# A change to a kernel

A Trainium2 kernel in raw Bass. Each change is traced through the code before it is run; then its result is given, and at the end why.

## The inputs

From the reference program:

~~~python
D_MODEL = 1024
BATCH = 1
SEQ = 512
DEPTH = 1
HEAD_DIM = 64
SB_HEADS = 8
SB_WIDTH = SB_HEADS * HEAD_DIM
RW_HEADS = 8
RW_WIDTH = RW_HEADS * HEAD_DIM
DECAY_LORA = 64
ICLR_LORA = 64
GATE_LORA = 160
N_BRANCHES = 2
SHIFT_WIDTH = 3 * RW_WIDTH + DECAY_LORA + ICLR_LORA + GATE_LORA
IN_COLS = 3 * SB_WIDTH + SHIFT_WIDTH + N_BRANCHES * D_MODEL
N_GROUPS = 4
EXPERTS_PER_GROUP = 8
N_EXPERTS = N_GROUPS * EXPERTS_PER_GROUP
TOP_K_IN_GROUP = 2
D_EXPERT = 512
Q_BLOCK = 128
NORM_EPS = 1e-6
GN_EPS = 64e-5
L2_EPS = 1e-12
kernel_name = 'hybrid_stickbreak_rwkv7_hmoe_block'
_drawn_inputs = setup_inputs
def setup_inputs(seed: int = 0) -> dict:
    key = jax.random.key(seed)
    ks = jax.random.split(key, 32)
    f32 = jnp.float32
    L = DEPTH
    def nrm(k, shape, scale):
        return jax.random.normal(k, shape, f32) * scale
    return {
        'x': nrm(ks[0], (BATCH, SEQ, D_MODEL), 1.0),
        'c': nrm(ks[1], (BATCH, D_MODEL), 1.0),
        'w_mod': nrm(ks[2], (L, D_MODEL, 6 * D_MODEL), 0.5 * D_MODEL ** -0.5),
        'b_mod': nrm(ks[3], (L, 6 * D_MODEL), 0.01),
        'norm_gains': 1.0 + nrm(ks[4], (L, 4, D_MODEL), 0.02),
        'w_in': nrm(ks[5], (L, D_MODEL, IN_COLS), D_MODEL ** -0.5),
        'gate_bias': nrm(ks[6], (L, N_BRANCHES * D_MODEL), 0.01),
        'shift_mu': jax.random.uniform(ks[7], (L, SHIFT_WIDTH), f32),
        'w0': nrm(ks[8], (L, RW_WIDTH), 0.5),
        'w_decay_up': nrm(ks[9], (L, DECAY_LORA, RW_WIDTH), 0.5 * DECAY_LORA ** -0.5),
        'a0': nrm(ks[10], (L, RW_WIDTH), 0.1),
        'w_iclr_up': nrm(ks[11], (L, ICLR_LORA, RW_WIDTH), ICLR_LORA ** -0.5),
        'w_gate_up': nrm(ks[12], (L, GATE_LORA, RW_WIDTH), GATE_LORA ** -0.5),
        'k_k': 0.85 + nrm(ks[13], (L, RW_WIDTH), 0.05),
        'k_a': 1.0 + nrm(ks[14], (L, RW_WIDTH), 0.05),
        'r_k': nrm(ks[15], (L, RW_HEADS, HEAD_DIM), 0.1),
        'lnx_w': 1.0 + nrm(ks[16], (L, RW_WIDTH), 0.02),
        'lnx_b': nrm(ks[17], (L, RW_WIDTH), 0.01),
        'w_o_sb': nrm(ks[18], (L, SB_WIDTH, D_MODEL), SB_WIDTH ** -0.5),
        'w_o_rw': nrm(ks[19], (L, RW_WIDTH, D_MODEL), RW_WIDTH ** -0.5),
        'w_out': nrm(ks[20], (L, D_MODEL, D_MODEL), D_MODEL ** -0.5),
        'w_group': nrm(ks[21], (L, D_MODEL, N_GROUPS), D_MODEL ** -0.5),
        'w_router': nrm(ks[22], (L, D_MODEL, N_EXPERTS), D_MODEL ** -0.5),
        'w_up1': nrm(ks[23], (L, N_EXPERTS, D_MODEL, D_EXPERT), D_MODEL ** -0.5),
        'w_up3': nrm(ks[24], (L, N_EXPERTS, D_MODEL, D_EXPERT), D_MODEL ** -0.5),
        'w_down': nrm(ks[25], (L, N_EXPERTS, D_EXPERT, D_MODEL), D_EXPERT ** -0.5),
    }
def setup_inputs(seed=0):
    import zlib
    import numpy as np
    out = dict(_drawn_inputs(seed))
    spreads = {}
    factors = {'gate_bias': 7.372, 'k_k': 4.407, 'lnx_w': 3.122, 'lnx_b': 8.0}
    for name, (base, spread) in spreads.items():
        noise = np.random.default_rng([zlib.crc32(name.encode()), seed]).standard_normal(out[name].shape)
        drawn = base * np.exp(spread * noise) if base else spread * noise
        out[name] = __import__('jax').numpy.asarray(drawn.astype(out[name].dtype))
    for name, factor in factors.items():
        out[name] = (out[name] * factor).astype(out[name].dtype)
    return out
~~~

## The kernel

This version passes the check below. Parts that the changes do not touch are left out, as marked.

~~~python
from contextlib import ExitStack
import numpy as np
import concourse.bass as bass
from concourse import mybir
F32 = mybir.dt.float32
F32R = mybir.dt.float32r
I32 = mybir.dt.int32
ALU = mybir.AluOpType
ACT = mybir.ActivationFunctionType
AX = mybir.AxisListType.X
P = 128
T = 512
D = 1024
KD = D // P
NT = T // P
# ... lines 16 to 21 left out
E = 32
EG = 8
NG = 4
CAP = 64
NSET = 3
LOOPED = 30
MAXO = 18
LAST = LOOPED + MAXO
MAXB = LAST + E - LOOPED
# ... lines 31 to 91 left out
def build(nc, x, c, w_mod, b_mod, gains, w_in, gate_bias, shift_mu, w0, w_decay_up, a0, w_iclr_up, w_gate_up,
# ... lines 93 to 95 left out
    with ctx:
# ... lines 97 to 105 left out
        with (nc.sbuf_tensor("results", [P, D], F32R) as yo, nc.sbuf_tensor("key_rows", [P, 2, T], F32) as key_rows,
              nc.sbuf_tensor("key_diagonals", [P, 2, NT, P], F32) as key_diag):
            pass
        with nc.sbuf_tensor("h2_tiles", [P, 2, D], F32) as h2tok:
            pass
        h_lo_first = sb("h_lower_first", [P, 6, T], F32R)
        with (nc.sbuf_tensor("w_upper", [P, 3, KD, P], F32R) as w_hi, nc.sbuf_tensor("h_lower_last", [P, 2, T], F32R) as h_lo_last,
              nc.sbuf_tensor("w_lower1", [P, 4096], F32R) as w_lo1, nc.sbuf_tensor("w_lower2", [P, 4096], F32R) as w_lo2,
              nc.sbuf_tensor("between0", [P, 6 * 2048], F32), nc.sbuf_tensor("wo1_lower", [P, KD, T], F32R) as wo1_lower,
              nc.sbuf_tensor("between1", [P, 7 * 2048], F32), nc.sbuf_tensor("h_upper", [P, KD, T], F32R) as h_hi):
            pass
        with nc.sbuf_tensor("m_lower", [P, KD, T], F32R) as m_lower:
            pass
        with (nc.sbuf_tensor("over0", [P, 4096], F32), nc.sbuf_tensor("wo0_lower", [P, KD, 512], F32R) as wo0_lower,
              nc.sbuf_tensor("over1", [P, 4096 + 1024], F32), nc.sbuf_tensor("m_upper0", [P, 2, 512], F32R) as m_upper0,
              nc.sbuf_tensor("beside_rows", [P, 2048], F32), nc.sbuf_tensor("m_upper2", [P, 4, 512], F32R) as m_upper2,
              nc.sbuf_tensor("over2", [P, 6 * 2048], F32), nc.sbuf_tensor("wo0_upper0", [P, 4, 512], F32R) as wo0_upper0,
              nc.sbuf_tensor("over3", [P, 2048], F32), nc.sbuf_tensor("wo0_upper1", [P, 4, 512], F32R) as wo0_upper1,
              nc.sbuf_tensor("over4", [P, 2048], F32), nc.sbuf_tensor("m_upper1", [P, 2, 512], F32R) as m_upper1,
              nc.sbuf_tensor("over5", [P, 3072], F32), nc.sbuf_tensor("wo1_upper", [P, KD, 512], F32R) as wo1_upper):
            pass
        with (nc.sbuf_tensor("on0", [P, 3 * 4096 + 2048], F32), nc.sbuf_tensor("orw_upper0", [P, 2, D], F32R) as orw_upper0,
              nc.sbuf_tensor("on1", [P, 6 * 2048], F32), nc.sbuf_tensor("orw_upper1", [P, 2, D], F32R) as orw_upper1,
              nc.sbuf_tensor("on2", [P, 2048], F32), nc.sbuf_tensor("y_lower", [P, FT, T], F32R) as y_lo,
              nc.sbuf_tensor("on3", [P, 3 * 2048], F32), nc.sbuf_tensor("orw_lower1", [P, 2, D], F32R) as orw_lower1):
            pass
        ring = sb("ring", [P, 3, 4096])
        with nc.sbuf_tensor("under_gates", [P, 2 * 2048], F32), nc.sbuf_tensor("gate_upper", [P, 2, KD, P], F32R) as gate_hi:
            pass
        with nc.sbuf_tensor("below", [P, 10 * 2048], F32), nc.sbuf_tensor("sp_parts", [P, 4, ZW], F32R) as sp_parts:
            pass
        with nc.sbuf_tensor("under_back", [P, 12 * 2048 + 512], F32), nc.sbuf_tensor("back", [P, NSET, T], F32R) as back:
# ... lines 138 to 142 left out
        with nc.sbuf_tensor("h_lower_kept", [P, 2, T], F32R) as h_kept:
# ... lines 144 to 150 left out
        rt = sb("rt", [P, 2048 // 4])
# ... lines 152 to 154 left out
        nblk_i = sb("nblk_i", [1, 24], I32)
        ps = ctx.enter_context(nc.psum_tensor("ps", [P, 8, 512], F32))
        psf = ps[:, :, :].rearrange("p b n -> p (b n)")
        def K(name):
            a, w = CONST[name]
            return cst[:, a:a + w]
        def V(name, i=None, n=1):
            a, w = PAR[name]
            return par[:, a:a + w] if i is None else par[:, a + i:a + i + n]
        def S(i, n=1):
            return arena[:, i:i + n, :].rearrange("p a b -> p (a b)")
# ... lines 166 to 180 left out
        AR = S(s_AR, 2).rearrange("p (f c a t) -> p f c a t", f=FT, c=NCH, a=2)
# ... lines 182 to 190 left out
        rows = S(s_rows, 2).rearrange("p (m n) -> p m n", m=4)
# ... lines 192 to 217 left out
        hrow = [S(14, 1)[:, 512 * u:512 * u + 512] for u in range(NSET)]
        hgT = S(12, 1)[:, 0:512].rearrange("p (k s) -> p k s", k=KD)
# ... lines 220 to 223 left out
        key, w_slot, w_now, std2 = route2[:, 0:2 * NT], route2[:, 8:8 + MAXB], route2[:, 64:64 + NSET], route2[:, 72:72 + NT]
# ... lines 225 to 237 left out
            return ps[:, FIN_BANK[t]:FIN_BANK[t] + 2, :]
        def up_pair(u, k):
            if u == 0:
                return ring[:, 0:2, 512 * k:512 * k + 512]
            q, o = k // 4, 512 * (k % 4)
            first, step = ((8, 2), (0, 15))[u - 1]
            return arena[:, first + q:first + q + step + 1:step, o:o + 512]
# ... lines 245 to 251 stand in the diff
        silp_ready, mod_done, wr_in = sem("silp_ready"), sem("mod_done"), sem("wr_in")
        prow_zero, rows_in, rows_turned = sem("prow_zero"), sem("rows_in"), sem("rows_turned")
        consts_in, params_in, lora_in, x_in = sem("consts_in"), sem("params_in"), sem("lora_in"), sem("x_in")
        ring_in = [sem(f"place{i}_in") for i in range(7)]
        dve_chunk = sem("dve_chunk")
        act_link, dve_link = sem("act_link"), sem("dve_link")
        acc_ready, modcol_done, modcol_ready = sem("acc_ready"), sem("modcol_done"), sem("modcol_ready")
# ... lines 259 to 289 left out
        modc_turned, rows_moved = sem("modc_turned"), sem("rows_moved")
        register_pass = sem("register_pass")
        y_done, rstd1, x1_ready, rstd2, x1T_done, x1T_evac = (sem(n) for n in (
            "y_done", "rstd1", "x1_ready", "rstd2", "x1T_done", "x1T_evac"))
        half_squared = sem("half_squared")
        h2_moved, table_ready = sem("h2_moved"), sem("table_ready")
        logit_done, gsum_ready, oh_ready, rank_done, factor_ready, table_done, route_ready = (sem(n) for n in (
# ... lines 297 to 299 left out
        zeroed, idx_link = sem("zeroed"), sem("idx_link")
        w_now_ready, back_step = sem("w_now_ready"), sem("back_step")
        back_done, back_added, yo_upper, x1_back = (sem(n) for n in (
            "back_done", "back_added", "yo_upper", "x1_back"))
        hg_done, hg_ready, up_done, sil_ready, hid_ready, ht_done, ht_ready, down_done, yo_ready = (sem(n) for n in (
# ... lines 305 to 307 left out
        BACK_BANK, FIN_BANK = (4, 6, 4, 6), (4, 6, 0, 2)
# ... lines 309 to 340 left out
        before = {}
# ... lines 342 to 367 left out
        def ring_place(n):
            if slot_of[n] >= 5:
                return S({5: 6, 6: 11}[slot_of[n]], 2)
            at = {3: 4096, 4: 4096 + 2048}.get(slot_of[n], 4096 * slot_of[n])
# ... lines 372 to 420 left out
        def _(sp):
            sp.wait_ge(params_in, 16 * N_SMALL)
            for n, (name, src, width, sl) in enumerate(chunk_table):
# ... lines 424 to 440 left out
                if name == "WO0":
                    sp.wait_ge(sb_gated, KD)
                    sp.wait_ge(rows_moved, 16)
                    for m in range(4):
                        if m in (0, 3):
                            sp.dma_start(rows[:, 0, :] if m == 0 else row_out, mod_dram[m, :].partition_broadcast(P)).then_inc(rows_moved, 16)
                        else:
                            sp.dma_start(V(("SH1", "A1")[m - 1]), mod_dram[m, :].rearrange("(p k) -> p k", k=KD)).then_inc(rows_moved, 16)
# ... lines 449 to 463 left out
            load_first(1, 1)
            sp.wait_ge(y_done, 2 * NT)
            load_expert(sp, 0, 0, 0)
            load_expert(sp, 0, 1, 0)
            load_expert(sp, 1, 1, 1)
            sp.wait_ge(x1_ready, 2 * NT)
# ... lines 470 to 476 stand in the diff
                    sp.wait_ge(up_half, NSET * it + (u + 1))
                    load_expert(sp, u, 0, NSET * it + (NSET + u))
                    sp.wait_ge(up_done, NSET * it + (u + 1))
                    load_expert(sp, u, 1, NSET * it + (NSET + u))
                    sp.wait_ge(down_done, NSET * it + (u + 1))
                    load_expert(sp, u, 2, NSET * it + (NSET + u))
            sp.wait_ge(route_ready, 1)
            n_over = sp.value_load(nblk_i[0:1, 1:2], min_val=0, max_val=MAXO // NSET)
            with sp.If(n_over > 0):
                with sp.Fori(0, n_over) as it:
                    for u in range(NSET):
                        e = sp.value_load(nblk_i[0:1, bass.ds(NSET * it + 2 + u, 1)], min_val=0, max_val=E - 1)
                        sp.wait_ge(up_half, NSET * it + (LOOPED + u + 1 - NSET))
                        load_expert(sp, u, 0, e)
                        sp.wait_ge(up_done, NSET * it + (LOOPED + u + 1 - NSET))
                        load_expert(sp, u, 1, e)
                        sp.wait_ge(down_done, NSET * it + (LOOPED + u + 1 - NSET))
# ... lines 494 to 497 left out
            again = sp.value_load(nblk_i[0:1, 20:21], min_val=LOOPED // NSET - 1, max_val=(LOOPED + MAXO) // NSET - 1)
            for u in range(E - LOOPED):
                sp.wait_ge(up_half, NSET * again + (u + 1))
                sp.sem_inc(register_pass, 1)
                load_expert(sp, u, 0, LOOPED + u)
                sp.wait_ge(up_done, NSET * again + (u + 1))
                sp.sem_inc(register_pass, 1)
                load_expert(sp, u, 1, LOOPED + u)
                sp.wait_ge(down_done, NSET * again + (u + 1))
                sp.sem_inc(register_pass, 1)
                load_expert(sp, u, 2, LOOPED + u)
            sp.wait_ge(up_done, NSET * again + NSET)
            sp.sem_inc(register_pass, 1)
            for t in range(NT):
                sp.dma_start(x1_stored[t], h2_dram[P * t:P * t + P, :]).then_inc(h2_moved, 16)
# ... lines 513 to 520 left out
        def _(pool):
# ... lines 522 to 562 left out
                nc.gpsimd.tensor_tensor(orw_lo[k], whole_k, orw_hi[k].bitcast(F32), ALU.subtract).then_inc(w_split, 1)
            def output_weight_lower(half, k):
                pool.wait_ge(w_rounded, W_ROUNDED + KD * half + k + 1)
                nc.gpsimd.tensor_tensor(wo_lo[half][k], chunk(("WO1", "WO0")[half], KD)[:, k, :], wo_hi[half][k].bitcast(F32), ALU.subtract).then_inc(w_split, 1)
            for k in range(KD):
                output_weight_lower(0, k)
            for k in range(KD):
# ... lines 570 to 577 stand in the diff
                    out=hrow[u], out_offset=None, in_=h2_dram.rearrange("t (j n) -> (t j) n", j=2),
# ... lines 579 to 592 stand in the diff
                    nc.gpsimd.tensor_copy(idx_now[:, u:u + 1], idx_i[:, bass.ds(NSET * it + (NSET + u), 1)]).then_inc(idx_link, 1)
                    pool.wait_ge(idx_link, NSET * it + (u + 1))
                    pool.sem_inc(register_pass, 1)
                    gather_rows(u, idx_now[:, u:u + 1])
                    pool.wait_ge(yo_ready, NSET * it + (u + 1))
                    nc.gpsimd.tensor_copy(w_now[:, u:u + 1], w_slot[:, bass.ds(NSET * it + (NSET + u), 1)]).then_inc(w_now_ready, 1)
            for u in range(E - LOOPED):
                pool.wait_ge(hg_done, NSET * again + (u + 1))
                pool.sem_inc(register_pass, 1)
                gather_rows(u, idx_i[:, LAST + u:LAST + u + 1])
            pool.wait_ge(h2_moved, 2 * 16 * NT)
# ... lines 604 to 610 left out
        def _(act):
            links = [0]
            def link(ins):
                links[0] += 1
                ins.then_inc(act_link, 1)
                act.wait_ge(act_link, links[0])
# ... lines 617 to 643 left out
            A(V("rs", 8, 4), V("ss", 0, 4), ACT.Exp, scale=-0.5).then_inc(rstd0, 1)
            act.wait_ge(mod_done, 1)
            def weight_upper(n):
# ... lines 647 to 650 left out
                A(upper(n), chunk(name, KD)[:, ks, cols], ACT.Copy).then_inc(w_rounded, 1)
            weight_upper(0)
            weight_upper(1)
            for k in range(KD):
# ... lines 655 to 657 left out
                if k % 2 == 0:
                    act.wait_ge(xT_done, k + 1)
                    A(h_first[:, k, :], ps[:, X_BANK[k], :], ACT.Identity, scale=V("A1", k), bias=V("SH1", k)).then_inc(xT_even, 1)
# ... lines 661 to 663 left out
                A(h_hi[:, k, :], h_first[:, k, :], ACT.Copy).then_inc(h_rounded, 1)
# ... lines 665 to 780 left out
            for n in range(5 * FT):
                w_out_of_psum(n)
                if n % FT == FT - 1:
                    output_evac(n // FT + 3)
                    if n // FT < 3:
                        at = slice(2 * (n // FT), 2 * (n // FT) + 2)
# ... lines 787 to 800 left out
            for b in range(4):
                act.wait_ge(hp_done, 2 * (b // 2) + 2)
                for f0 in range(2):
                    first = 4 * (b // 2) + (b + f0) % 2
# ... lines 805 to 815 left out
            def gate_evac(n):
                act.wait_ge(mix_done, 2 * KD + n + 1)
                A(gates_rw[:, n, :], ps[:, 2 + n % 2, :], ACT.Sigmoid, bias=V("gb", KD + n)).then_inc(gr_evac, 1)
            for cc in range(NCH):
# ... lines 820 to 822 left out
                A(SAs[:, cc % 2, :].rearrange("p (g b v) -> p g b v", b=2, v=HD),
                  ps[:, 4:6, 256:384].rearrange("p b (g v) -> p g b v", v=HD), ACT.Copy).then_inc(sa_evac, 1)
                act.wait_ge(yc_done, cc + 1)
                for a in (0, HD):
                    A(S4(s_y)[a:a + HD, :, C * cc:C * cc + C],
                      ps[HD - a:2 * HD - a, 7 if cc % 2 else 0, 0:256].rearrange("p (f t) -> p f t", f=FT),
                      ACT.Copy).then_inc(yc_evac, 1)
# ... lines 830 to 839 left out
            for f in range(FT):
# ... lines 841 to 843 left out
                A(norm, norm, ACT.Exp, scale=-0.5).then_inc(gn_rstd, 1)
            for f in range(FT):
                act.wait_ge(yrw_ready, f + 1)
                A(y_hi[f], S4(s_y)[:, f, :], ACT.Copy).then_inc(h_rounded, 1)
# ... lines 848 to 850 left out
            def output_weight_upper(half, k):
                A(wo_hi[half][k], chunk(("WO1", "WO0")[half], KD)[:, k, :], ACT.Copy).then_inc(w_rounded, 1)
            arrived(act, "WO1")
            for k in range(KD):
                output_weight_upper(0, k)
                act.wait_ge(merged_ready, k + 1)
                A(m_hi[k], merged[:, k, :], ACT.Copy).then_inc(h_rounded, 1)
# ... lines 858 to 862 left out
            for t in range(NT):
                act.wait_ge(y_done, t + 1)
                link(A(squares[:, 0:512], ps[:, t, :], ACT.Square, accum_out=V("ss", t)))
                A(V("ss", t), V("ss", t), ACT.Identity, scale=1.0 / D, bias=eps_rms).then_inc(half_squared, 1)
            for t in range(NT):
# ... lines 868 to 871 left out
                A(V("rs", 4 + t), V("ss", 4 + t), ACT.Exp, scale=-0.5).then_inc(rstd1, 1)
                act.wait_ge(x1_ready, 2 * t + 2)
                if t == NT - 1:
                    act.wait_ge(x1T_done, NT + 1)
                    A(x1T[:, t % 2, 0:4, :], ps[:, 2, :].rearrange("p (k t) -> p k t", k=4), ACT.Copy).then_inc(x1T_evac, 1)
                link(A(squares, x1[:, t, :], ACT.Square, accum_out=V("ss", 8 + t)))
                link(A(V("ss", 8 + t), V("ss", 8 + t), ACT.Ln, scale=1.0 / D, bias=eps_rms))
                A(V("rs", 8 + t), V("ss", 8 + t), ACT.Exp, scale=-0.5).then_inc(rstd2, 1)
                if t < NT - 1:
                    act.wait_ge(x1T_done, t + 1)
                    A(x1T[:, t % 2, :, :], psf[:, 1024 * (t % 2):1024 * (t % 2) + D].rearrange("p (k t) -> p k t", k=KD),
                      ACT.Copy).then_inc(x1T_evac, 1)
                act.wait_ge(rstd2, t + 1)
                if t >= 2:
                    act.wait_ge(h2_moved, 16 * t)
                link(A(halves_of(h2tok[:, t % 2, :]), by_halves(x1[:, t, :]), ACT.Copy, scale=V("rs", 8 + t)))
                act.dma_start(h2_dram[P * t:P * t + P, :], h2tok[:, t % 2, :]).then_inc(h2_moved, 16)
            act.wait_ge(oh_ready, 2)
            A(rt[:, 16:32], rt[:, 0:16], ACT.Exp)
# ... lines 891 to 900 stand in the diff
                if final:
                    nc.scalar.preload_act_table_set("natural_log_exp_and_others")
                if loaded is not None:
                    act.wait_ge(w_now_ready, loaded)
                act.wait_ge(down_done, blocks)
                for a, h in ((0, 0), (HD, 512)):
                    last = A(yo[a:a + HD, h:h + 512], ps[a:a + HD, DOWN_BANK, :], ACT.Copy, scale=weight[a:a + HD, :])
                    if final or a:
                        last.then_inc(yo_upper, 1)
# ... lines 910 to 915 stand in the diff
            expert_act(NSET * again + (NSET + 1), w_slot[:, LAST:LAST + 1])
            expert_act(NSET * again + (NSET + 2), w_slot[:, LAST + 1:LAST + 2], final=True)
            act.wait_ge(h2_moved, 2 * 16 * NT)
            for t in range(NT):
                if t < 2:
                    A(row_order(x1_rows[t]), in_row_order(x1_stored[t]), ACT.Copy, scale=std2[:, t:t + 1]).then_inc(x1_ready, 1)
# ... lines 922 to 926 left out
                A(V("rs", 12 + t), V("ss", 12 + t), ACT.Exp, scale=-0.5).then_inc(fin_rstd, 1)
        @block.vector
        def _(dve):
            links = [0]
            def link(ins):
                links[0] += 1
                ins.then_inc(dve_link, 1)
                dve.wait_ge(dve_link, links[0])
            TT, TS, STT, CP = (nc.vector.tensor_tensor, nc.vector.tensor_scalar, nc.vector.scalar_tensor_tensor,
# ... lines 936 to 943 left out
            def mod_rows_out(j):
                dve.wait_ge(mod_done, j + 1)
                row, half = EARLY[j] // 2, EARLY[j] % 2
                CP(acc_e[:, row, 512 * half:512 * half + 512], ps[:, 5 + j % 2, :]).then_inc(acc_ready, 1)
# ... lines 948 to 967 left out
            for t in range(NT):
                TS(xn[:, t, :], xin[:, t, :], V("rs", 8 + t), None, ALU.mult).then_inc(xn_ready, 1)
# ... lines 970 to 972 left out
            CP(par[:, PAR["bmod"][0]:PAR["bmod"][0] + 3 * KD], ps[:, 7, 2 * P:2 * P + 3 * KD]).then_inc(par_ready, 1)
            mod_rows_out(1)
            dve.wait_ge(par_ready, 1)
            def modulation_columns(half):
                at = 4 * half
# ... lines 978 to 980 left out
                STT(V("A1", at, 4), V("A1", at, 4), 1.0, V("g0", at, 4), ALU.add, ALU.mult).then_inc(modcol_ready, 1)
            def odd_rows(half):
                dve.wait_ge(modcol_ready, half + 1)
                for k in (4 * half + 1, 4 * half + 3):
                    dve.wait_ge(xT_done, k + 1)
                    TS(h_first[:, k, :], ps[:, X_BANK[k], :], V("A1", k), V("SH1", k), ALU.mult, ALU.add).then_inc(xT_odd, 1)
# ... lines 987 to 1022 left out
                    ins = nc.vector.tensor_tensor_scan(S4(s_cum)[:, f, sl], K("ones")[:, 0:C], S4(s_sig)[:, f, sl], 0.0,
                                                       ALU.mult, ALU.add)
# ... lines 1025 to 1188 left out
            dve.wait_ge(rows_moved, 80)
# ... lines 1190 to 1197 left out
            io = K("iota64").rearrange("p (o n) -> p o n", o=1)
            o1 = lambda a: a.rearrange("p (t o) -> p t o", o=1)
            R = rview
            ohg, tmg = R(144, 16, 4), R(160, 16, 4)
            gmax, i_g, m1, m2, i1, i2 = (o1(rt[:, a:a + 4]) for a in (40, 44, 48, 52, 56, 60))
            ml, tme, oh1, oh2, oh = (R(a, 128, 4) for a in (176, 304, 432, 560, 688))
# ... lines 1204 to 1206 left out
            def choose(t0):
# ... lines 1208 to 1228 left out
                TT(of(oh), of(oh1), of(oh2), ALU.add).then_inc(oh_ready, 1)
            for t in range(NT):
# ... lines 1231 to 1239 left out
                STT(x1[:, t, 512:1024], y_late[:, t, :], V("rs", 4 + t), x1[:, t, 512:1024], ALU.mult, ALU.add).then_inc(x1_ready, 1)
                STT(x1[:, t, 0:512], y, V("rs", 4 + t), x1[:, t, 0:512], ALU.mult, ALU.add).then_inc(x1_ready, 1)
            dve.wait_ge(x1T_done, NT)
            CP(x1T[:, (NT - 1) % 2, 4:KD, :], ps[:, 3, :].rearrange("p (k t) -> p k t", k=4)).then_inc(x1T_evac, 1)
            dve.wait_ge(rstd2, NT)
            logits_out(2)
            link(logits_out(3))
            choose(2)
            turn = rt[:, 248:248 + 2 * NT]
            place = rt[:, 200 + 2 * NT * 5:200 + 2 * NT * 6]
            i12 = rt[:, 56:64]
            STT(turn.rearrange("p (c t) -> p c t", c=2), i_g.rearrange("p t o -> p o t").broadcast_to((P, 2, NT)), -float(EG),
# ... lines 1252 to 1259 stand in the diff
                    K("m64")[:, 1:8].rearrange("p (m o) -> p m o", o=1).broadcast_to((P, 7, E)), ALU.is_gt))
            link(nc.vector.tensor_reduce(nov.rearrange("p (e o) -> p e o", o=1), cmp7.rearrange("p m e -> p e m"), AX, ALU.add))
            link(nc.vector.tensor_tensor_scan(ends, K("ones")[:, 0:E], nov, float(LOOPED), ALU.mult, ALU.add))
            link(TT(base, ends, nov, ALU.subtract))
            N2 = 2 * NT
            oh12, tm12 = R(432, 256, N2), R(1680, 256, N2)
            rk_, bs_, q_, blk_, rr = (rt[:, 200 + N2 * a:200 + N2 * a + N2] for a in range(5))
            by_choice = lambda a: a.rearrange("p (c t) e -> p c (t e)", c=2)
# ... lines 1268 to 1274 stand in the diff
                    K("m64")[:, 1:8].rearrange("p (o m) -> p o m", o=1).broadcast_to((P, N2, 7)), ALU.is_ge))
            link(nc.vector.tensor_reduce(o1(q_), c7, AX, ALU.add))
            link(STT(blk_, bs_, -1.0, q_, ALU.add, ALU.add))
            link(TT(blk_, blk_, place, ALU.subtract))
            link(STT(blk_, q_, 0.0, blk_, ALU.is_gt, ALU.mult))
            TT(blk_, blk_, place, ALU.add)
            link(STT(rk_, turn, 2.0, rk_, ALU.mult, ALU.add))
            link(STT(rr, q_, -float(CAP), rk_, ALU.mult, ALU.add))
# ... lines 1283 to 1293 stand in the diff
            link(STT(key, blk_, float(CAP), rr, ALU.mult, ALU.add))
            for c in range(2):
                TT(key_diag[:, c], ident3.broadcast_to((P, NT, P)), o1(key[:, NT * c:NT * c + NT]).broadcast_to((P, NT, P)),
                   ALU.mult).then_inc(factor_ready, 1)
            def rows_turned_in(count):
                dve.wait_ge(hg_done, count)
                for k in range(KD):
# ... lines 1301 to 1325 stand in the diff
            link(STT(rt[:, 68:72], rt[:, 36:40], 1.0, rt[:, 64:68], ALU.add, ALU.mult))
# ... lines 1327 to 1334 stand in the diff
            def yo_lower(blocks, weight, final=False):
                dve.wait_ge(yo_upper, blocks)
                for a, h in ((0, 0), (HD, 512)):
                    o = HD - a
                    if final and a:
                        last.then_inc(yo_ready, 1)
                        dve.wait_ge(yo_upper, blocks + 1)
# ... lines 1342 to 1345 left out
            def back_rows(u, turn):
                b, slot = back[:, u, :], slot_key[:, u:u + 1]
                if u == 0:
                    dve.wait_ge(back_step, turn_steps * turn + 1)
                TS(b, key_rows[:, 0, :], slot, None, ALU.is_equal).then_inc(back_step, 1)
                dve.wait_ge(back_step, turn_steps * turn + (2 * u + 2))
                STT(b, key_rows[:, 1, :], slot, b.bitcast(F32), ALU.is_equal, ALU.add).then_inc(back_step, 1)
                if u == NSET - 1:
                    dve.wait_ge(back_step, turn_steps * turn + turn_steps)
                    TS(slot_key, slot_key, float(NSET * CAP), None, ALU.add).then_inc(back_step, 1)
            def expert_dve(before, rows, weight, first=False, last=False):
# ... lines 1357 to 1368 stand in the diff
                if not last:
                    rows_turned_in(before + 2)
                if not first:
# ... lines 1372 to 1388 stand in the diff
            def back_rows_last(u):
                b, slot = back[:, u, :], K("slot")[:, NSET + u:NSET + u + 1]
                link(TS(b, key_rows[:, 0, :], slot, None, ALU.is_equal))
                STT(b, key_rows[:, 1, :], slot, b.bitcast(F32), ALU.is_equal, ALU.add)
            for u in range(E - LOOPED):
                expert_dve(NSET * again + (NSET + u), lambda: back_rows_last(u), w_slot[:, LAST + u:LAST + u + 1],
                           last=(u == E - LOOPED - 1))
# ... lines 1396 to 1419 left out
        def _(pe):
# ... lines 1421 to 1524 left out
            for n in range(len(proj_tiles), N_UNITS):
                pe.wait_ge(w_split, n + 1)
                for kk in range(2):
                    k = 2 * (n - len(proj_tiles)) + kk
                    hi, lo = upper(n)[:, kk, :], lower(n)[:, kk, :]
                    for t in range(NT):
                        at, b = slice(P * t, P * t + P), banks[t]
# ... lines 1532 to 1725 left out
            for cc in range(NCH):
                at = 256 * (cc % 4 // 2)
# ... lines 1728 to 1736 left out
            for cc in range(NCH):
# ... lines 1738 to 1764 left out
                for f in range(FT):
                    for step in range(3):
                        for a in (0, HD):
                            if step < 2 and cc < NCH - 1:
                                turn, rows_, cols = (tok[s_Bt], sa, slice(HD * f, HD * f + HD)) if step == 0 else (
# ... lines 1770 to 1774 left out
                            if step > 0 or cc:
                                turn, moved = ((cur[:, HD * f:HD * f + HD], AR[:, f, cc, 1, :]),
# ... lines 1777 to 1782 left out
            for f in range(FT):
                mm(ps[:, GN_BANK[f], :], K("blk"), S4(s_y)[:, f, :], start=True, stop=True).then_inc(gn_sum, 1)
            pe.wait_ge(st_evac, NCH - 1)
            pe.wait_ge(zc_evac, NCH)
            for f in range(FT):
                pe.wait_ge(gn_sq, f + 1)
                pe.wait_ge(yrw_mean, f + 1)
                mm(ps[:, GN_BANK[4 + f], :], K("blk"), S4(s_y2)[:, f, :], start=True, stop=True).then_inc(gn_sqsum, 1)
# ... lines 1791 to 1793 left out
            for f in range(KD):
# ... lines 1795 to 1798 left out
                for k in range(FT):
# ... lines 1800 to 1802 left out
                    at = slice(P * f, P * f + P)
# ... lines 1804 to 1807 left out
            def transposes_x1(t):
                if t:
                    pe.wait_ge(x1T_evac, t)
                for half in (1, 0):
# ... lines 1812 to 1814 left out
                    if t == NT - 1 or half == 0:
                        last.then_inc(x1T_done, 1)
# ... lines 1817 to 1822 left out
            def output_products(half, t, k):
# ... lines 1824 to 1826 left out
                at, bank = slice(P * t, P * t + P), 4 * half + t
# ... lines 1828 to 1843 left out
            def idle_products(count):
                for _ in range(count):
                    mm(ps[:, 1, :], K("ones"), cst[:, 0:512], start=True, stop=True, skip_group_check=True)
# ... lines 1847 to 1851 left out
            oh = rview(688, 128, 4)
            def ranks(t0):
                pe.wait_ge(oh_ready, t0 // 2 + 1)
                mm(ps[:, 4, E * t0:E * (t0 + 2)], K("before"), oh[:, t0:t0 + 2, :], start=(t0 == 0), stop=False, skip_group_check=True)
                for q in (t0, t0 + 1):
                    last = mm(ps[:, 4, E * (q + 1):E * (NT + 1)].rearrange("p (t e) -> p t e", e=E), K("ones"),
                              oh[:, q:q + 1, :].broadcast_to((P, NT - q, E)), start=False, stop=(q == NT - 1), skip_group_check=True)
# ... lines 1859 to 1880 stand in the diff
                turned(u)
            def turned(u):
                hv = hrow[u].rearrange("p (q k) -> p k q", k=KD // 2)
                for k in range(KD // 2):
                    last = tr(ps[:, 0, P * k:P * k + P], hv[:, k, :], ident)
                last.then_inc(hg_done, 1)
            def send_back(u, t, bank):
                for h in range(2):
# ... lines 1889 to 1897 stand in the diff
                            pe.wait_ge(yo_ready, before)
                            pe.wait_ge(back_added, NT * before - 3)
                            for t in range(2):
                                send_back((u - 1) % NSET, t, BACK_BANK[t]).then_inc(back_done, 1)
                        pe.wait_ge(w_in_sem[u][1], it * 32 + 32)
                    for hf in range(2):
                        last = mm(ps[64 * hf:64 * hf + 64, UP_BANK, :].rearrange("p (m n) -> p m n", m=2), hgT[:, k, :],
                                  up_pair(u, k)[:, :, 256 * hf:256 * hf + 256], start=(k == 0), stop=(k == KD - 1))
                last.then_inc(up_done, 1)
            def expert_down(u, it, before):
                pe.wait_ge(hid_ready, NSET * it + (u + 1))
                for j in range(2):
                    last = tr(ps[:, 1, P * j:P * j + P], hid.rearrange("p (n j) -> p j n", j=2)[:, j, :], ident)
                last.then_inc(ht_done, 1)
                if before is not None:
                    pe.wait_ge(back_added, NT * before - 1)
                    for t in (2, 3):
                        send_back((u - 1) % NSET, t, BACK_BANK[t]).then_inc(back_done, 1)
                pe.wait_ge(ht_ready, NSET * it + (u + 1))
                pe.wait_ge(w_in_sem[u][2], it * down_in(u) + down_in(u))
                hv2 = hidT.rearrange("p (j h s) -> p j h s", j=2, h=2)
                for k in range(4):
                    wd = eset_down[u][k // 2].rearrange("p (k n) -> p k n", k=2)
                    for hf in range(2):
                        last = mm(ps[64 * hf:64 * hf + 64, DOWN_BANK, :], hv2[:, k % 2, k // 2, :],
                                  wd[:, k % 2, 512 * hf:512 * hf + 512], start=(k == 0), stop=(k == 3))
                last.then_inc(down_done, 1)
            def slot_weights():
# ... lines 1926 to 1949 stand in the diff
            again = pe.value_load(nblk_i[0:1, 20:21], min_val=LOOPED // NSET - 1, max_val=(LOOPED + MAXO) // NSET - 1)
            with pe.Fori(0, again) as it:
                for u in range(NSET):
                    expert(u, it + 1, NSET * it + (NSET + u))
            expert(0, again + 1, NSET * again + NSET)
            expert(1, again + 1, NSET * again + (NSET + 1), last=True)
# ... lines 1956 to 1961 left out
            pe.wait_ge(back_added, NT * NSET * again + (NT * (NSET + 1) + 1))
            pe.sem_inc(register_pass, 1)
            carried_sums(0)
            pe.wait_ge(yo_ready, NSET * again + (NSET + 2))
# ... lines 1966 to 1968 left out
            pe.wait_ge(yo_ready, NSET * again + (NSET + 3))
# ... lines 1970 to 1993 left out
~~~

## The check

Each version is built for the chip and then run in the instruction-level simulator with its race detector on. The run must end, and the outputs must be finite and agree with the reference within bounds. A version can fail by a data race, a semaphore race, a deadlock, NaN or inf, wrong values, a read of memory that it has not written, or a refusal by the build. The simulator fills memory that was never written with NaN and refuses most reads of bytes that still belong to an earlier tile.

## Change 1, to the kernel above

~~~diff
--- before.py
+++ after.py
@@ -245,7 +245,8 @@
         row_out = raw[:, :, :].rearrange("p a n -> p (a n)")[:, 0:D]
         rsc = S(12, 1)
         selb = S(13, 1)[:, 0:2 * NT * MAXB].rearrange("p (c t b) -> p c t b", c=2, t=NT)
-        ovb = S(13, 1)[:, 400:400 + MAXO * E].rearrange("p (m e) -> p m e", e=E)
+        picked = S(13, 1)[:, 1024:1280].rearrange("p (t s) -> p t s", t=NT)
+        ovb = S(13, 1)[:, 1280:1280 + MAXO * E].rearrange("p (m e) -> p m e", e=E)
         def rview(a, n, t):
             return rsc[:, a:a + n].rearrange("p (t n) -> p t n", t=t)
         fin_sq = S(2)[:, 0:D]
@@ -470,7 +471,7 @@
             load_first(0, 0)
             load_first_down(0)
             sp.wait_ge(logit_done, NT)
-            sp.wait_ge(rows_moved, 16 * 5 + 2)
+            sp.wait_ge(rows_moved, 16 * 5 + 1)
             load_first(1, 0)
             with sp.Fori(0, LOOPED // NSET - 1) as it:
                 for u in range(NSET):
@@ -570,8 +571,11 @@
                 output_weight_lower(1, k)
             pool.wait_ge(x1_ready, 2 * NT)
             nc.gpsimd.memset(S(14)[:, 0:512 * NSET], 0.0).then_inc(zeroed, 1)
+            pool.wait_ge(h2_moved, 16 * NT)
+            pool.wait_ge(table_done, 1)
+            nc.gpsimd.memset(S(3), 0.0)
+            nc.gpsimd.memset(S(4), 0.0).then_inc(zeroed, 1)
             pool.wait_ge(zeroed, 1)
-            pool.wait_ge(h2_moved, 16 * NT)
             pool.wait_ge(table_ready, 1)
             def gather_rows(u, index):
                 nc.gpsimd.indirect_dma_start(
@@ -579,14 +583,10 @@
                     in_offset=bass.IndirectOffsetOnAxis(ap=index, axis=0), bounds_check=2 * T - 1, oob_is_err=False).then_inc(hrow_in[u], 16)
             for u in range(1, NSET):
                 gather_rows(u, idx_i[:, u:u + 1])
+            pool.wait_ge(table_ready, 2)
+            nc.gpsimd.tensor_copy(w_now, w_slot[:, 0:NSET]).then_inc(w_now_ready, NSET)
             pool.wait_ge(route_ready, 1)
             again = pool.value_load(nblk_i[0:1, 20:21], min_val=LOOPED // NSET - 1, max_val=(LOOPED + MAXO) // NSET - 1)
-            pool.wait_ge(x1T_done, NT + 1)
-            pool.wait_ge(table_done, 2)
-            nc.gpsimd.memset(S(3), 0.0)
-            nc.gpsimd.memset(S(4), 0.0).then_inc(zeroed, 1)
-            pool.wait_ge(table_ready, 2)
-            nc.gpsimd.tensor_copy(w_now, w_slot[:, 0:NSET]).then_inc(w_now_ready, NSET)
             with pool.Fori(0, again) as it:
                 for u in range(NSET):
                     pool.wait_ge(hg_done, NSET * it + (u + 1))
@@ -891,10 +891,13 @@
             A(rt[:, 36:40], rt[:, 32:36], ACT.Exp).then_inc(gsum_ready, 1)
             act.wait_ge(zeroed, 1)
             act.wait_ge(table_done, 1)
-            A(hrow[0][0:CAP, :], ps[0:CAP, 0, :], ACT.Copy).then_inc(rows_moved, 1)
-            act.wait_ge(route_ready, 1)
+            A(hrow[0], ps[:, 0, :], ACT.Copy).then_inc(rows_moved, 1)
+            act.wait_ge(factor_ready, 2)
+            act.wait_ge(hg_done, 1)
+            for k in range(KD):
+                at = P * (k % 4) + CAP * (k // 4)
+                A(hgT[:, k, :], ps[:, 0, at:at + CAP], ACT.Identity, scale=V("A1", k), bias=V("SH1", k)).then_inc(hg_ready, 1)
             nc.scalar.preload_act_table_set("silu_and_others")
-            again = act.value_load(nblk_i[0:1, 20:21], min_val=LOOPED // NSET - 1, max_val=(LOOPED + MAXO) // NSET - 1)
             def expert_act(blocks, weight, loaded=None, final=False):
                 act.wait_ge(up_done, blocks)
                 A(sil, ps[:, UP_BANK, 0:256], ACT.Silu).then_inc(sil_ready, 1)
@@ -910,6 +913,8 @@
             act.wait_ge(h2_moved, 16 * NT)
             for u in range(NSET):
                 expert_act(u + 1, w_now[:, u:u + 1], NSET)
+            act.wait_ge(route_ready, 1)
+            again = act.value_load(nblk_i[0:1, 20:21], min_val=LOOPED // NSET - 1, max_val=(LOOPED + MAXO) // NSET - 1)
             with act.Fori(0, again) as it:
                 for u in range(NSET):
                     expert_act(NSET * it + (NSET + u + 1), w_now[:, u:u + 1], NSET * it + (NSET + u + 1))
@@ -1252,8 +1257,14 @@
                 i12.rearrange("p (c t) -> p c t", c=2), ALU.mult, ALU.add)
             link(TS(place, i12, float(LOOPED), float(MAXO), ALU.is_ge, ALU.mult))
             link(TT(place, place, i12, ALU.add))
+            of_first = rt[:, 440:440 + NT]
+            dve.wait_ge(oh_ready, 2)
+            link(TT(o1(of_first), oh[:, :, 0:1], o1(V("rs", 8, NT)), ALU.mult))
             dve.wait_ge(rank_done, 1)
             rk_all, cnt = ps[:, 4, 0:NT * E], ps[:, 4, NT * E:NT * E + E]
+            rank_first = rk_all.rearrange("p (t e) -> p t e", e=E)[:, :, 0:1]
+            link(TT(picked, io[:, :, 0:CAP].broadcast_to((P, NT, CAP)), rank_first.broadcast_to((P, NT, CAP)), ALU.is_equal))
+            TT(picked, picked, o1(of_first).broadcast_to((P, NT, CAP)), ALU.mult).then_inc(factor_ready, 1)
             nov, ends, base = rt[:, 104:136], rt[:, 136:168], rt[:, 168:200]
             cmp7 = R(944, 7 * E, 7)
             link(TT(cmp7, cnt.rearrange("p (o e) -> p o e", o=1).broadcast_to((P, 7, E)),
@@ -1268,7 +1279,8 @@
             link(TT(by_choice(tm12), rk_all.rearrange("p (o n) -> p o n", o=1).broadcast_to((P, 2, NT * E)),
                     by_choice(oh12), ALU.mult))
             link(nc.vector.tensor_reduce(o1(rk_), tm12, AX, ALU.add))
-            link(TT(tm12, oh12, base.rearrange("p (o e) -> p o e", o=1).broadcast_to((P, N2, E)), ALU.mult))
+            TT(tm12, oh12, base.rearrange("p (o e) -> p o e", o=1).broadcast_to((P, N2, E)), ALU.mult).then_inc(factor_ready, 1)
+            dve.wait_ge(factor_ready, 2)
             link(nc.vector.tensor_reduce(o1(bs_), tm12, AX, ALU.add))
             c7 = R(944, 7 * N2, N2)
             link(TT(c7, o1(rk_).broadcast_to((P, N2, 7)),
@@ -1283,11 +1295,6 @@
             link(TS(turn, rr, float(CAP), -float(CAP), ALU.is_ge, ALU.mult))
             link(TT(rr, rr, turn, ALU.add))
             link(TT(R(1168, 512, N2), io[:, :, 0:CAP].broadcast_to((P, N2, CAP)), o1(rr).broadcast_to((P, N2, CAP)), ALU.is_equal))
-            in_first = rt[:, 440:448]
-            link(STT(in_first.rearrange("p (c t) -> p c t", c=2), blk_.rearrange("p (c t) -> p c t", c=2), 0.0,
-                     V("rs", 8, NT).rearrange("p (o t) -> p o t", o=1).broadcast_to((P, 2, NT)), ALU.is_equal, ALU.mult))
-            link(TT(R(512, 512, N2), R(1168, 512, N2), o1(in_first).broadcast_to((P, N2, CAP)), ALU.mult))
-            TT(rsc[:, 1680:1936], rsc[:, 512:768], rsc[:, 768:1024], ALU.add).then_inc(factor_ready, 1)
             ohb = selb.rearrange("p c t b -> p (c t) b")
             for i in range(N2):
                 TS(ohb[:, i, :], K("iota64")[:, 0:MAXB], blk_[:, i:i + 1], K("dest")[:, i:i + 1], ALU.is_equal, ALU.mult).then_inc(factor_ready, 1)
@@ -1301,25 +1308,22 @@
                     at = P * (k % 4) + CAP * (k // 4)
                     last = TS(hgT[:, k, :], ps[:, 0, at:at + CAP], V("A1", k), V("SH1", k), ALU.mult, ALU.add)
                 last.then_inc(hg_ready, 1)
-            dve.wait_ge(zeroed, 1)
-            dve.wait_ge(table_done, 1)
-            CP(hrow[0][CAP:P, :], ps[CAP:P, 0, :]).then_inc(rows_moved, 1)
             dve.wait_ge(table_done, 2)
             TS(idx_i[:, :], ps[:, 3, 0:MAXB], nowhere, None, ALU.add).then_inc(table_ready, 1)
-            ov = ovb
-            b18 = K("blk18")[0:1, :].rearrange("p (m o) -> p m o", o=1).broadcast_to((1, MAXO, E))
-            link(TT(ov[0:1], ends[0:1].rearrange("p (o e) -> p o e", o=1).broadcast_to((1, MAXO, E)), b18, ALU.is_le))
-            over_e = rt[0:1, 260:260 + MAXO]
-            link(nc.vector.tensor_reduce(over_e.rearrange("p (m o) -> p m o", o=1), ov[0:1], AX, ALU.add))
-            rows_turned_in(1)
-            link(TS(over_e, over_e, float(E - 1), None, ALU.min))
-            link(CP(nblk_i[0:1, 2:2 + MAXO], over_e))
-            lt6 = rt[0:1, 280:280 + MAXO // NSET]
-            link(TT(lt6, K("blk18")[0:1, 0:MAXO:NSET], ends[0:1, E - 1:E].broadcast_to((1, MAXO // NSET)), ALU.is_lt))
-            link(nc.vector.tensor_reduce(rt[0:1, 288:289], lt6, AX, ALU.add))
-            link(CP(nblk_i[0:1, 1:2], rt[0:1, 288:289]))
-            link(TS(nblk_i[0:1, 0:1], rt[0:1, 288:289], float(LOOPED // NSET), None, ALU.add))
-            TS(nblk_i[0:1, 20:21], rt[0:1, 288:289], float(LOOPED // NSET - 1), None, ALU.add).then_inc(route_ready, 1)
+            def blocks_over():
+                ov = ovb
+                b18 = K("blk18")[0:1, :].rearrange("p (m o) -> p m o", o=1).broadcast_to((1, MAXO, E))
+                link(TT(ov[0:1], ends[0:1].rearrange("p (o e) -> p o e", o=1).broadcast_to((1, MAXO, E)), b18, ALU.is_le))
+                over_e = rt[0:1, 260:260 + MAXO]
+                link(nc.vector.tensor_reduce(over_e.rearrange("p (m o) -> p m o", o=1), ov[0:1], AX, ALU.add))
+                link(TS(over_e, over_e, float(E - 1), None, ALU.min))
+                link(CP(nblk_i[0:1, 2:2 + MAXO], over_e))
+                lt6 = rt[0:1, 280:280 + MAXO // NSET]
+                link(TT(lt6, K("blk18")[0:1, 0:MAXO:NSET], ends[0:1, E - 1:E].broadcast_to((1, MAXO // NSET)), ALU.is_lt))
+                link(nc.vector.tensor_reduce(rt[0:1, 288:289], lt6, AX, ALU.add))
+                link(CP(nblk_i[0:1, 1:2], rt[0:1, 288:289]))
+                link(TS(nblk_i[0:1, 0:1], rt[0:1, 288:289], float(LOOPED // NSET), None, ALU.add))
+                TS(nblk_i[0:1, 20:21], rt[0:1, 288:289], float(LOOPED // NSET - 1), None, ALU.add).then_inc(route_ready, 1)
             dve.wait_ge(gsum_ready, 1)
             gs = o1(rt[:, 64:68])
             link(nc.vector.tensor_reduce(gs, rt[:, 16:32].rearrange("p (t n) -> p t n", t=NT), AX, ALU.add))
@@ -1327,8 +1331,6 @@
             link(nc.vector.reciprocal(routf[:, 0:4], rt[:, 68:72]))
             link(TT(routf[:, 4:8], routf[:, 0:4], rt[:, 36:40], ALU.mult))
             CP(slot_key, K("slot")[:, 0:NSET]).then_inc(back_step, 1)
-            dve.wait_ge(route_ready, 1)
-            again = dve.value_load(nblk_i[0:1, 20:21], min_val=LOOPED // NSET - 1, max_val=(LOOPED + MAXO) // NSET - 1)
             def add_back(t, sent):
                 dve.wait_ge(back_done, sent)
                 TT(two_banks(acc[:, t, :]), two_banks(acc[:, t, :]), ps[:, BACK_BANK[t]:BACK_BANK[t] + 2, :], ALU.add).then_inc(back_added, 1)
@@ -1357,12 +1359,15 @@
                 if not first:
                     add_back(0, NT * before - 3)
                     add_back(1, NT * before - 2)
-                rows()
+                    rows()
                 dve.wait_ge(sil_ready, before + 1)
                 TT(hid, sil, ps[:, UP_BANK, 256:512], ALU.mult).then_inc(hid_ready, 1)
                 dve.wait_ge(ht_done, before + 1)
                 CP(hidT, ps[:, 1, 0:256]).then_inc(ht_ready, 1)
                 if first:
+                    dve.wait_ge(table_done, 3)
+                    dve.wait_ge(h2_moved, 16 * NT)
+                    CP(key_rows[:, :, :], ps[:, BACK_BANK[1]:BACK_BANK[1] + 2, :]).then_inc(back_added, 1)
                     dve.wait_ge(table_done, 4)
                     CP(w_slot, ps[:, BACK_BANK[0], 0:MAXB]).then_inc(table_ready, 1)
                     dve.wait_ge(table_ready, 2)
@@ -1372,17 +1377,19 @@
                     add_back(2, NT * before - 1)
                     add_back(3, NT * before)
                 yo_lower(before + 1, weight, last)
+                if first:
+                    dve.wait_ge(back_added, 1)
+                    rows()
+                    blocks_over()
+                    dve.wait_ge(zeroed, 2)
             nc.vector.reciprocal(std2, V("rs", 8, NT))
             ohw = selw.rearrange("p c t b -> p (c t) b")
             for i in range(N2):
                 TS(ohw[:, i, :], K("iota64")[:, 0:MAXB], blk_[:, i:i + 1], routf[:, i:i + 1], ALU.is_equal, ALU.mult).then_inc(factor_ready, 1)
-            dve.wait_ge(table_done, 3)
-            dve.wait_ge(h2_moved, 16 * NT)
-            CP(key_rows[:, :, :], ps[:, BACK_BANK[1]:BACK_BANK[1] + 2, :]).then_inc(back_added, 1)
-            dve.wait_ge(back_added, 1)
-            dve.wait_ge(zeroed, 2)
             for u in range(NSET):
                 expert_dve(u, lambda: back_rows(u, 0), w_now[:, u:u + 1], first=(u == 0))
+            dve.wait_ge(route_ready, 1)
+            again = dve.value_load(nblk_i[0:1, 20:21], min_val=LOOPED // NSET - 1, max_val=(LOOPED + MAXO) // NSET - 1)
             with dve.Fori(0, again) as it:
                 for u in range(NSET):
                     expert_dve(NSET * it + (NSET + u), lambda: back_rows(u, it + 1), w_now[:, u:u + 1])
@@ -1859,22 +1866,23 @@
                 return last
             ranks(0)
             ranks(2).then_inc(rank_done, 1)
-            idle_products(7)
+            idle_products(1)
             pe.wait_ge(factor_ready, 1)
-            picked = rview(1680, 256, 4)
             for t in range(NT):
                 for h in range(2):
                     last = mm(ps[CAP * h:CAP * h + CAP, 0, :].rearrange("p (q k) -> p q k", k=KD // 2), picked[:, t, :],
                               by_halves(x1[:, t, :])[:, h], start=(t == 0), stop=(t == NT - 1))
             last.then_inc(table_done, 1)
-            for ch in range(2):
-                ohr = rview(1168 + 256 * ch, 256, 4)
-                for t in range(NT):
-                    pe.wait_ge(factor_ready, 1 + NT * ch + t + 1)
-                    for hf in range(2):
-                        last = mm(ps[64 * hf:64 * hf + 64, 3, 0:MAXB], ohr[:, t, :], selb[:, ch, t, :], start=(ch == 0 and t == 0),
-                                  stop=(ch == 1 and t == NT - 1))
-            last.then_inc(table_done, 1)
+            idle_products(1)
+            def index_products():
+                for ch in range(2):
+                    ohr = rview(1168 + 256 * ch, 256, 4)
+                    for t in range(NT):
+                        pe.wait_ge(factor_ready, 2 + NT * ch + t + 1)
+                        for hf in range(2):
+                            last = mm(ps[64 * hf:64 * hf + 64, 3, 0:MAXB], ohr[:, t, :], selb[:, ch, t, :], start=(ch == 0 and t == 0),
+                                      stop=(ch == 1 and t == NT - 1))
+                last.then_inc(table_done, 1)
             def turn_rows(u, count):
                 pe.wait_ge(hrow_in[u], count * 16)
                 pe.sem_inc(register_pass, 1)
@@ -1889,9 +1897,14 @@
                     ins = mm(ps[:, bank + h, :], back[:, u, P * t:P * t + P], yo[:, 512 * h:512 * h + 512], start=True, stop=True)
                 return ins
             def expert_up(u, it, before):
-                pe.wait_ge(hg_ready, NSET * it + (u + 1))
+                if before is not None:
+                    pe.wait_ge(hg_ready, NSET * it + (u + KD))
                 pe.wait_ge(w_in_sem[u][0], it * 32 + 32)
                 for k in range(KD):
+                    if before is None:
+                        pe.wait_ge(hg_ready, k + 1)
+                        if k == 3:
+                            index_products()
                     if k == KD // 2:
                         last.then_inc(up_half, 1)
                         if before is not None:
@@ -1926,24 +1939,28 @@
                 for c in range(2):
                     ohr = rview(1168 + 256 * c, 256, 4)
                     for t in range(NT):
-                        pe.wait_ge(factor_ready, 2 * NT + 3 + NT * c + t + 1)
+                        pe.wait_ge(factor_ready, 2 * NT + 4 + NT * c + t + 1)
                         for hf in range(2):
                             last = mm(ps[64 * hf:64 * hf + 64, BACK_BANK[0], 0:MAXB], ohr[:, t, :], selw[:, c, t, :],
                                       start=(c == 0 and t == 0), stop=(c == 1 and t == NT - 1))
                 last.then_inc(table_done, 1)
-            pe.wait_ge(rows_moved, 16 * 5 + 2)
+            def key_products():
+                for c in range(2):
+                    pe.wait_ge(factor_ready, 2 * NT + 2 + c + 1)
+                    last = mm(ps[:, BACK_BANK[1] + c, :], K("ones"), key_diag[:, c].rearrange("p t q -> p (t q)"), start=True, stop=True)
+                last.then_inc(table_done, 1)
+            pe.wait_ge(rows_moved, 16 * 5 + 1)
             turned(0)
-            for c in range(2):
-                pe.wait_ge(factor_ready, 2 * NT + 1 + c + 1)
-                last = mm(ps[:, BACK_BANK[1] + c, :], K("ones"), key_diag[:, c].rearrange("p t q -> p (t q)"), start=True, stop=True)
-            last.then_inc(table_done, 1)
             def expert(u, turn, before, last=False):
                 expert_up(u, turn, before)
                 if before is None:
+                    key_products()
                     slot_weights()
-                if not last:
+                elif not last:
                     turn_rows((u + 1) % NSET, turn + 1)
                 expert_down(u, turn, before)
+                if before is None:
+                    turn_rows((u + 1) % NSET, turn + 1)
             for u in range(NSET):
                 expert(u, 0, u if u else None)
             pe.wait_ge(route_ready, 1)
~~~

### Trace

1. The diff in order.
 - Views: `picked` at S(13) columns 1024:1280; `ovb` moves to 1280:1856.
 - SP and PE wait for `rows_moved` 81 instead of 82.
 - Pool: the memsets of S(3) and S(4) move up behind `h2_moved` 64 and `table_done` 1. The `w_now` copy precedes `route_ready`.
 - ACT: copies all of bank 0 to `hrow[0]`, then writes `hgT` in eight steps, each raising `hg_ready`. Its `route_ready` load moves after the first three experts.
 - DVE routing: `picked` is formed from ranks of expert 0, and `factor_ready` gains one increment (the `tm12` product).
 - DVE: `hrow` half copy and `rows_turned_in(1)` go. `blocks_over()` becomes a function. The `key_rows` copy, first `rows()` and `blocks_over()` move into `expert_dve` with `first`.
 - PE: fewer idle products, `index_products` inside the first `expert_up` at k = 3, `key_products` and `slot_weights` after it, `turn_rows(1)` after the first `expert_down`. The `hg_ready` threshold is u + KD.

2. Space. `picked` needs 4*64 = 256 columns, ending at 1280. `ovb` needs 18*32 = 576, ending at 1856 < 2048. `selb` takes 2*4*56 = 448 columns if MAXB = 48 + 2 = 50 gives 400; LAST = 48, MAXB = 50, so 400. No overlap.

3. `factor_ready`. DVE raises: `picked` 1, `tm12` 2, eight `ohb` up to 10, two `key_diag` 11 and 12, eight `ohw` 13 to 20. PE waits: 1; 2+4ch+t+1 = 3..10; 2*4+2+c+1 = 11, 12; 2*4+4+4c+t+1 = 13..20. All match. The reduce into `bs_` reads `tm12` behind `factor_ready` 2.

4. Does `picked` equal the old selection? Expert 0 has local index 0, so its `turn` adds nothing, and ranks 0..63 match the iota directly. `of_first` carries the one-hot of expert 0 times the rms factor. Only one TT input, `rank_first`, is in PSUM. The values appear equivalent as printed.

5. `rows_moved`. Five DMAs give 80 and ACT gives one, hence 81. ACT's increment follows `table_done` 1, which follows DVE work placed after `dve.wait_ge(rows_moved, 80)`. It cannot fill that count early.

6. `hg_ready`. ACT raises it to 8, with PE waiting k + 1 for each k. Block 1 waits 0 + 1 + 8 = 9, given by DVE's `rows_turned_in(2)`. Block 3 (it = 1, u = 0) waits 3 + 8 = 11, given by the fourth block's turn. Counts agree. ACT's reads of V("A1") follow `factor_ready` 2, after DVE's wait for the row DMAs.

7. Is there a deadlock around the index table? DVE waits for `table_done` 2 before `idx_i`. PE gives it at k = 3 after `hg_ready` 4, which needs ACT, `hg_done` 1 and `rows_moved` 81, none of which waits on `idx_i`. Pool's gather of rows 1 then feeds `turn_rows(1)`, after the first `expert_down`. DVE gives `ht_ready` before waiting for `table_done` 3 and 4 or `hg_done` 2. No cycle closes here.
 The numbers of `UP_BANK` and `DOWN_BANK` are in lines left out, so bank 3 under the open up group rests on them.

8. Pool memsets. `table_done` 1 comes after all earlier PE work in order, and DVE's x1 work precedes it. `h2_moved` 64 covers ACT's normalised rows. The increment to `zeroed` 2 precedes DVE's wait at the end of the first expert, before any `add_back`. No printed reader of S(3) or S(4) is left exposed.

9. `key_rows` shares bytes with `h2tok` (4 to 8 KiB from the base). The copy waits for `h2_moved` 64, and its increment makes `back_added` 1. `key_diag` at 8 to 12 KiB lies past `h2tok`. That place is covered.

10. Who writes `back[:, 0, :]` before PE reads it? In the old body `rows()` stood before `TT(hid, ...)`, and so before `yo_lower` and its `yo_ready`. In the new one, for the first expert, DVE runs: hid, hidT, `key_rows` copy with `back_added` 1, `w_slot`, `rows_turned_in(2)` giving `hg_ready` 9, `yo_lower(1)` giving `yo_ready` 1, `dve.wait_ge(back_added, 1)`, and only then `rows()`, which writes `back[:, 0, :]` by TS and STT.

11. The reader: PE's `expert_up(1, 0, 1)`. At k = 4 it executes `pe.wait_ge(yo_ready, before)` with before = 1, `pe.wait_ge(back_added, NT * before - 3)` = 1, then `send_back((u - 1) % NSET, t, BACK_BANK[t])` with u - 1 = 0, whose matmul has `back[:, u, P * t:P * t + P]` as stationary operand. Can another wait cover it? `hg_ready` 9 is raised before `rows()`. `w_in_sem[1][0]` and `[1][1]` are weight DMAs. `hrow_in[1]` was waited for by `turn_rows(1)` and comes from Pool's gather. `back_step`, the semaphore that `rows()` raises, has no printed PE wait, and `send_back` holds only the matmuls.

12. Could engine order help? PE and DVE are separate instruction streams, and the Trainium skill (The Big Picture) states that they synchronize only through semaphores. `yo_ready` 1 fires on a DVE instruction earlier than `rows()`, so it says nothing of the later writes. Timing may well put the two 512-element DVE operations before PE's fifth k step, but nothing enforces it. For blocks 1 and 2, `rows()` keeps its place before `yo_lower`, so `yo_ready` 2 and 3 cover their writes; only block 0 is exposed.

13. Weighing. Thresholds, spaces and the moved memsets close as far as printed. The write of `back[:, 0, :]` after `yo_ready` 1 has no edge to the matmul that reads it. It is unordered on every schedule, so the race detector should report it. A read of unwritten bytes would need PE to overtake DVE, which is less likely. The forecast is a data race between DVE's `back_rows(0, 0)` and PE's first `send_back`.

Verdict before the run: it fails with a data race (chance of passing: 8 in 100).

### Result

The version failed with a data race.

~~~text
RaceCondition: Single-core race (core 0)
READ(back) without proper synchronization with prior op WRITE(back) which is DVE instruction #557, but this READ is only synchronized with DVE instructions through #556.
Prior Instruction I-2670 : DVE TensorScalarPtr wait:S[back_step]>=1 out=[dt.float32r@back_set:[[1536, 128], [1, 512]]] in=[dt.float32@key_rows_set:[[1024, 128], [1, 512]], dt.float32@ST_set+80:[[512, 128], [1, 1]]] op0=AluOpType.is_equal reverse0=False op1=AluOpType.bypass reverse1=False apply_transpose=False is_tensor_scalar_addr=False is_scalar_tensor_tensor=False is_tensor_tensor_scan=False negate_second_output=False  update:S[back_step]++1
Current Instruction I-6889 :  PE Matmult wait:S[back_added]>=1 out=[dt.float32@ps_set+2048:[[4096, 128], [1, 512]]] in=[dt.float32r@results_set:[[1024, 128], [1, 512]], dt.float32r@back_set:[[1536, 128], [1, 128]]] start_tensor_calc=True stop_tensor_calc=True tile_size=(128, 128) tile_position=(0, 0) 
~~~

## Trying a fix

Steps 10 to 12 found this. I-2670, DVE instruction #557, is the `is_equal` TS of `back_rows(0, 0)`; I-6889 is `send_back`'s matmul, waiting for `back_added` 1 and synchronized only through #556. The moved `rows()` must precede `yo_lower(1)`, whose `yo_ready` 1 PE already awaits.

~~~diff
--- before.py
+++ after.py
@@ -1377,8 +1377,9 @@
                     add_back(2, NT * before - 1)
                     add_back(3, NT * before)
-                yo_lower(before + 1, weight, last)
                 if first:
                     dve.wait_ge(back_added, 1)
                     rows()
+                yo_lower(before + 1, weight, last)
+                if first:
                     blocks_over()
                     dve.wait_ge(zeroed, 2)
~~~

Both writes of `back[:, 0, :]` now precede the DVE instruction that raises `yo_ready` 1, for which PE waits before `send_back`. The `back_added` wait still guards `key_rows`, and `back_step` keeps its order and counts. No new wait on another engine appears, so no cycle arises. `blocks_over()` stays after the first block. The remaining risk is a second fault hidden behind this one, in the later blocks or in omitted lines. Chance of passing: 85 in 100.

The patched version passed the check.

The simulator run confirms that the race is gone and that no other fault shows; the patched version was not run on a chip. The patch cures the fault and gives up no permissible overlap on PE: the first products that PE issues after `yo_ready` 1 are those of `send_back`, which read what `rows()` writes. Pool's copy to `w_now[:, 0:1]`, which waits for `yo_ready` 1 and does not read `back`, came after `rows()` before the patch too, behind `route_ready` 1. `rows()` stays behind `TT(hid, ...)` and `blocks_over()` keeps its new place. The increment of `yo_ready` in a call of `yo_lower` without `final` is in left-out lines, so the fix rests on those lines as well as on the run that passed. The cause's "must precede" is too strong: a PE wait for `back_step` 3 before the first `send_back` would also order both writes.

## Why change 1 failed

The rule that decides the case is in the Trainium skill, The Big Picture: engines run their own streams and synchronize only through semaphores. Before the change `rows()` stood ahead of `yo_lower` on the same DVE queue, so `yo_ready` 1 covered both writes of `back[:, 0, :]`. A chip could be harmed too, by stale or half-formed selection rows in the matmul; not run there.

The trace in hindsight. The trace's forecast was right, and steps 10 and 11 decided it. Step 2 is false in "`selb` takes 2*4*56 = 448 columns": MAXB is 48 + 32 - 30 = 50, hence 2*4*50 = 400, as the same step ends up saying; `picked` starts at 1024 either way. Step 12's "Timing may well put the two 512-element DVE operations before PE's fifth k step" is a guess that no run supports. Step 7 left the numbers of `UP_BANK` and `DOWN_BANK` to left-out lines. The trace's findings on deadlock, `hg_ready` and `factor_ready` are borne out in the simulator by the patched version, which keeps those counts and waits. The trace named no second fault, and the run of the patched version showed none.

To carry over. When a producer is moved later on its engine's queue, look for every consumer on another engine whose wait was met by an increment that used to follow the producer, and recount whether that increment still comes after the write.
